# A change to a kernel

A Trainium2 kernel in raw Bass. Each change is traced through the code before it is run; then its result is given, and at the end why.

## The inputs

From the reference program:

~~~python
D_MODEL = 1024
BATCH = 1
SEQ = 256
DEPTH = 1
N_MEM = 256
SB_HEADS = 8
SB_HEAD_DIM = 64
SB_WIDTH = SB_HEADS * SB_HEAD_DIM
ML_HEADS = 4
ML_HEAD_DIM = 128
ML_WIDTH = ML_HEADS * ML_HEAD_DIM
ML_CONV = 4
ML_CHUNK = 128
XA_HEADS = 4
XA_HEAD_DIM = 128
XA_WIDTH = XA_HEADS * XA_HEAD_DIM
N_BRANCH = 3
D_FF = 2816
FF_CONV = 3
Q_BLOCK = 128
EPS = 1e-6
IN_SIZES = (SB_WIDTH, SB_WIDTH, SB_WIDTH, ML_WIDTH, ML_WIDTH, ML_WIDTH, ML_WIDTH,
            ML_HEADS, ML_HEADS, XA_WIDTH, N_BRANCH * D_MODEL)
IN_TOTAL = sum(IN_SIZES)
DEPTH_2 = 2
MEM_LEN = 256
HG_HEADS = 8
HG_KDIM = 128
HG_VDIM = 128
HG_QK_W = HG_HEADS * HG_KDIM
HG_WIDTH = HG_HEADS * HG_VDIM
HG_CHUNK = 64
MLA_HEADS = 8
MLA_NOPE = 64
MLA_ROPE = 32
MLA_VDIM = 64
MLA_WIDTH = MLA_HEADS * MLA_VDIM
MLA_Q_RANK = 256
MLA_KV_RANK = 128
ROPE_THETA = 10000.0
MEM_HEADS = 4
MEM_HDIM = 128
MEM_WIDTH = MEM_HEADS * MEM_HDIM
MIX_WIDTH = HG_WIDTH + MLA_WIDTH + MEM_WIDTH
IN_WIDTH = sum(IN_SIZES_2)
RMS_EPS = 1e-6
def setup_inputs(seed=0):
    out = dict(first_inputs(seed))
    for name, value in second_inputs(seed + 1).items():
        if name != "x":
            out[name + "_2"] = value
    return out
def setup_inputs(seed=0):
    import zlib
    import numpy as np
    out = dict(_drawn_inputs(seed))
    spreads = {}
    factors = {'g_mix': 3.499,
     'ml_conv_b': 8.0,
     'ml_b_i': 64.0,
     'ml_g_out': 8.0,
     'g_mem': 8.0,
     'xa_g_q': 8.0,
     'xa_g_k': 8.0,
     'g_ffn': 3.784,
     'ff_conv_b': 7.596,
     'mem_2': 6.149,
     'hgrn_lb_logits_2': 4.042,
     'hgrn_out_norm_2': 8.0,
     'mla_q_norm_2': 8.0,
     'mla_kv_norm_2': 8.0,
     'w_mla_uq_2': 4.52,
     'w_mla_uk_2': 5.019,
     'w_mla_uv_2': 2.892,
     'w_mem_k_2': 6.875,
     'w_mem_v_2': 5.94}
    for name, (base, spread) in spreads.items():
        noise = np.random.default_rng([zlib.crc32(name.encode()), seed]).standard_normal(out[name].shape)
        drawn = base * np.exp(spread * noise) if base else spread * noise
        out[name] = __import__('jax').numpy.asarray(drawn.astype(out[name].dtype))
    for name, factor in factors.items():
        out[name] = (out[name] * factor).astype(out[name].dtype)
    return out
~~~

## The kernel

This version passes the check below. Parts that the changes do not touch are left out, as marked.

~~~python
import contextlib
import math
import numpy as np
import concourse.bass as bass
from concourse import mybir
F32 = mybir.dt.float32
F32R = mybir.dt.float32r
U32 = mybir.dt.uint32
I32 = mybir.dt.int32
ALU = mybir.AluOpType
ACT = mybir.ActivationFunctionType
AX = mybir.AxisListType
P = 128
SEQ, DM = 256, 1024
NB = SEQ // P
KT = DM // P
EPS, LN_EPS, NEG = 1e-6, 1e-5, -1e30
# ... lines 18 to 20 left out
ML_H, ML_D = 4, 128
XA_H, XA_D = 4, 128
D_FF = 2816
FT = D_FF // P
HG_H, HG_D = 8, 128
MLA_H, NOPE, ROPE = 8, 64, 32
QK_D = NOPE + ROPE
Q_RANK, KV_RANK = 256, 128
TRI = P + P + P
HALVES = (64, 32, 16, 8, 4, 2, 1)
SMALL = HALVES[2:]
def constants():
    i, j = np.arange(P)[:, None], np.arange(P)[None, :]
    upto = (i <= j).astype(np.float32)
    every = np.ones((P, P), np.float32)
    none = np.zeros((P, P), np.float32)
    inv = 1.0 / (np.float32(10000.0) ** (np.arange(0, ROPE, 2, dtype=np.float32) / np.float32(ROPE)))
    pick = np.zeros((P, ML_H, P), np.float32)
    for h in range(ML_H):
        pick[h, h] = -1.0
    node = lambda h: (i % 32 // (2 * h) == np.arange(32)[None, :] // (2 * h))
    masks = [node(h) & (i % (2 * h) < h) & (np.arange(32)[None, :] % (2 * h) >= h) for h in SMALL]
    masks.append(i % 32 == np.arange(32)[None, :])
# ... lines 44 to 58 stand in the diff
        at[name] = (n, n + a.shape[1])
        n += a.shape[1]
    tree = np.zeros((P, NB, 1 + len(HALVES), P), np.float32)
    tree[:, 0, 0] = (i > j)
    tree[:, 1, 0] = (i <= j)
    for n_, h in enumerate(HALVES):
# ... lines 65 to 68 left out
    table = np.concatenate([np.asarray(a, np.float32) for a in parts.values()], 1)
    return np.ascontiguousarray(table), at, np.ascontiguousarray(tree.reshape(P, -1))
CONST, CONST_AT, TREE = constants()
# ... lines 72 to 225 left out
        self.mla_ptk = new("mla_ptk")
        self.mla_y = new("mla_y")
        self.mla_g = new("mla_g")
        self.mla_yh = new("mla_yh")
        self.mla_yl = new("mla_yl")
        self.hg_l = new("hg_l")
        self.hg_n = new("hg_n")
        self.hg_x = new("hg_x")
        self.hg_u = new("hg_u")
        self.hg_v = new("hg_v")
        self.hg_f = new("hg_f")
# ... lines 237 to 263 left out
UNITS = 8
def stack_kernel(nc, a, out):
    groups = [((None, name), ps) for name, ps in block1_groups(a)]
    for L in range(LAYERS):
# ... lines 268 to 277 left out
        elif key[1] in ("hgout1", "memg"):
# ... lines 279 to 289 left out
    with ctx:
# ... lines 291 to 295 left out
        act_hi = sb("act_hi", [P, KT, SEQ], F32R)
        act_lo = sb("act_lo", [P, KT, SEQ], F32R)
        y_hi = sb("y_hi", [P, FT, SEQ], F32R)
        y_lo = sb("y_lo", [P, FT, SEQ], F32R)
        tree = sb("tree_r", [P, NB, 1 + len(HALVES), P], F32R)
        X = sb("X", [P, NB, DM])
        const = sb("const", [P, CONST.shape[1]])
# ... lines 303 to 306 left out
        cur = sb("cur", [P, 4 + 2 * KT])
# ... lines 308 to 316 left out
        mix = ctx.enter_context(nc.psum_tensor("mix", [P, 4, 512], F32))
# ... lines 318 to 320 left out
        ident, ones = cst("ident"), cst("ones")
        tri = cst("tri").rearrange("p (b t) -> p b t", b=NB)
        pick = cst("pick").rearrange("p (h m) -> p h m", h=ML_H)
        level = cst("level").bitcast(U32).rearrange("p (l t) -> p l t", t=32)
        def ar(at, *dims):
            v = arena[:, at:at + math.prod(dims)]
            if len(dims) == 2:
                return v.rearrange("p (a b) -> p a b", b=dims[1])
            if len(dims) == 3:
                return v.rearrange("p (a b c) -> p a b c", b=dims[1], c=dims[2])
            return v
# ... lines 332 to 335 left out
        def f32(v):
            return v.bitcast(F32)
# ... lines 338 to 342 left out
            def link(ins):
                count[0] += 1
                ins.then_inc(sem, 1)
                eng.wait_ge(sem, count[0])
# ... lines 347 to 349 left out
        def out_of(name, L):
            g = place[L, name]
            return evac[g % 2], g // 2 + 1
        def bank(name, L=None):
            return proj[place[L, name] % 2][:, :, :]
        def tiles(name, L=None):
            return bank(name, L).rearrange("p b (j t) -> p (b j) t", t=SEQ)
        def stage(n, L):
            return s.mixed, n if L is None else STAGES1 + STAGES2 * L + n
        def pieces_until(name, L):
            return min(number[L, name][-1] + SPLIT, len(pieces))
        def ahead_of(name, L, n):
            return min(number[L, name][n] + SPLIT, len(pieces))
        MEM = ar(4096, NB, DM)
        XN = ar(6144, NB, DM)
        QK, QKV = ar(0, 16, P), ar(2048, NB, 512)
        QK_SQ, QKT, XP, XPT = ar(3072, 16, P), ar(5120, 8, SEQ), ar(3072, 8, SEQ), ar(7168, 8, SEQ)
        SBQK, SBV = ar(9216, 8, SEQ), ar(11264, NB, 512)
        SBA, SBB = ar(0, 4, TRI), ar(1536, 4, TRI)
        PRE, CV = ar(12288, 8, SEQ), ar(14336, 8, SEQ)
        MLV = ar(4096, NB, ML_H, ML_D + 1)
        MLO = ar(5136, NB, ML_H, ML_D)
        MLD, MLW = ar(0, 4, TRI), ar(1536, 4, TRI)
        MLH, MLSQ = ar(3072, 8, P), ar(6160, 8, P)
        MLY = ar(7184, NB, ML_H, ML_D)
        ROWS = [ar(8208 + 256 * n, SEQ) for n in range(4)]
        GATE, MERGED, GTMP = ar(9232, NB, DM), ar(11280, NB, DM), ar(0, NB, 512)
        FU = [ar(n * 1024, 4, SEQ) for n in range(2)]
        FG = [ar(2048 + n * 512, 2, SEQ) for n in range(2)]
        MEM2_AT = {None: ar(14336, NB, DM), 0: ar(12288, NB, DM)}
        CK = ar(0, NB, Q_RANK + KV_RANK + ROPE)
        MQT, MGT, MKT, MV = ar(4096, 4, SEQ), ar(1024, 4, SEQ), ar(10240, 4, SEQ), ar(11264, NB, 512)
        MP, MPT = ar(6144, 8, SEQ), ar(8192, 8, SEQ)
        LQ, LK = ar(1024, NB, MLA_H, QK_D), ar(2560, NB, MLA_H, QK_D)
        LV, LGT = ar(4096, NB, 512), ar(5120, 4, SEQ)
# ... lines 385 to 392 stand in the diff
        LNG, LNB = ar(12288, DM), ar(13312, DM)
        LF_hi = y_hi[:, 0:8, :].rearrange("p k t -> p (k t)").rearrange("p (b d) -> p b d", b=NB)
        LF_lo = y_lo[:, 0:8, :].rearrange("p k t -> p (k t)").rearrange("p (b d) -> p b d", b=NB)
        C_hi, C_lo = y_hi[:, 8:11, :], y_lo[:, 8:11, :]
        MEM_hi, MEM_lo = y_hi[:, 14:22, :], y_lo[:, 14:22, :]
        STG8, STG44, STG10, STG16 = arena[0:8, 14336:15360], arena[0:44, 15360:15872], arena[0:10, 15872:16000], arena[0:16, 16000:16128]
        TREE_IN = ar(12288, 2048)
        def halves(mul, u, i):
            l = 4 * (u % 2) + i
            half = P if l == 0 else HALVES[l - 1]
            heads = slice(u // 2 * 2, u // 2 * 2 + 2)
            z = HZ[u % 2][:, i, :, :].rearrange("p h t -> p (h t)").rearrange("p (n s x) -> p n s x", s=2, x=half)
            k, q = HKT[:, heads, :], HQT[:, heads, :]
            kq = bass.AP(tensor=k.tensor, offset=k.offset, ap=[k.ap[0], [2 * half, SEQ // half], [q.offset - k.offset + half, 2], [1, half]])
# ... lines 407 to 409 left out
        def both(v, b_step, n):
            return bass.AP(tensor=v.tensor, offset=v.offset, ap=[v.ap[0], [TRI, 2], [b_step, 2], [1, n]])
        block = ctx.enter_context(nc.Block())
        @block.sync
        def _(sp):
            sp.dma_start(const[:, 0:P], a["const"][:, 0:P]).then_inc(s.ident_in, 16)
            for b in range(NB):
                sp.dma_start(MEM[:, b, :], a["mem"][0, b * P:(b + 1) * P]).then_inc(s.mem_in, 16)
            for c, loads in enumerate(pieces):
# ... lines 419 to 428 left out
            for c in range(2):
                cols = slice(c * 512, (c + 1) * 512)
# ... lines 431 to 434 left out
        def _(pool):
# ... lines 436 to 443 left out
            pool.wait_ge(s.ml_s, 1)
            pool.dma_start(MEM2_AT[None], mem2).then_inc(s.mem2_in, 16)
            for L in range(LAYERS):
                if L + 1 < LAYERS:
# ... lines 448 to 453 stand in the diff
                pool.dma_start(LNB[:, :], a["ln_b_2"][L:L + 1, :].to_broadcast([P, DM])).then_inc(s.ln_in, 16)
        @block.tensor
        def _(pe):
            mm = nc.tensor.matmul
            def project(name, L, hi, lo, tile0=0, ready=None, part=None, half=None):
                g, ps, at = place[L, name], shape[L, name], number[L, name]
                begin_at, end_at = part or (0, len(ps))
                if g >= 2 and begin_at == 0:
                    pe.wait_ge(evac[g % 2], g // 2)
                o_feature, o_token = tiles(name, L), bank(name, L)
                total = sum(piece_dims(loads)[0] for loads in ps)
                seen = sum(piece_dims(loads)[0] for loads in ps[:begin_at])
                k0 = tile0 + seen
                for n in range(begin_at, end_at):
                    loads = ps[n]
                    slot = at[n] % SPLIT
                    pe.wait_ge(s.w_lo, at[n] + 1)
                    k, cols = piece_dims(loads)
                    if ready is not None:
                        ready(seen + k)
                    wh = whi[slot][:, 0:k * cols].rearrange("p (k c) -> p k c", c=cols)
                    wl = wlo[slot][:, 0:k * cols].rearrange("p (k c) -> p k c", c=cols)
                    last = None
                    if name.rstrip("0123456789") in FEATURE_MAJOR:
                        for j in range(cols // P):
                            o = o_feature[:, j, :]
                            for i in range(k):
                                begin, end = seen + i == 0, seen + i == total - 1
                                wc = slice(j * P, (j + 1) * P)
                                mm(o, wh[:, i, wc], hi[:, k0 + i, :], start=begin and j % 2 == 0, stop=False, skip_group_check=True)
                                mm(o, wh[:, i, wc], lo[:, k0 + i, :], start=False, stop=False, skip_group_check=True)
                                last = mm(o, wl[:, i, wc], hi[:, k0 + i, :], start=False, stop=end, skip_group_check=True)
                    else:
                        for b in range(NB):
                            o = o_token[:, b, 0:cols]
                            tb = slice(b * P, (b + 1) * P)
                            for i in range(k):
                                begin, end = seen + i == 0, seen + i == total - 1
                                mm(o, hi[:, k0 + i, tb], wh[:, i, :], start=begin, stop=False)
                                mm(o, hi[:, k0 + i, tb], wl[:, i, :], start=False, stop=False)
                                last = mm(o, lo[:, k0 + i, tb], wh[:, i, :], start=False, stop=end)
                            if half is not None and n == len(ps) - 1 and b == 0:
                                last.then_inc(half, 1)
                    last.then_inc(s.w_used, 1)
                    k0 += k
                    seen += k
# ... lines 500 to 524 left out
            def values(V, W, heads):
                for hh, h in enumerate(heads):
                    o = mix[64 * (h % 2):64 * (h % 2) + 64, 0, (hh // 2) * SEQ:(hh // 2 + 1) * SEQ]
                    mm(o, V[:, 0, h * 64:(h + 1) * 64], W[:, hh, 0:SEQ], start=True, stop=False)
                    last = mm(o[:, P:SEQ], V[:, 1, h * 64:(h + 1) * 64], W[:, hh, SEQ:TRI], start=False, stop=True)
                return last
# ... lines 531 to 535 left out
            pe.wait_ge(*stage(1, None))
# ... lines 537 to 539 left out
            pe.wait_ge(*stage(2, None))
# ... lines 541 to 543 left out
            pe.wait_ge(*stage(3, None))
# ... lines 545 to 550 left out
            nc.tensor.transpose(mix[:, 2, 16:32], STG16, ident[0:16, 0:16]).then_inc(s.par_t, 1)
# ... lines 552 to 567 left out
            for grp, more in enumerate((("mlq", "mlk"), ("mlv", "mlo"))):
# ... lines 569 to 571 left out
                else:
                    pe.wait_ge(*stage(4, None))
# ... lines 574 to 589 left out
                values(SBV, SBA, range(4 * grp, 4 * grp + 4)).then_inc(s.sb_y, 1)
# ... lines 591 to 594 left out
            pe.wait_ge(*stage(5, None))
# ... lines 596 to 604 left out
            mm(mix[:, 2, 4:8], tri[:, 1, P:SEQ], LF[:, 1, :], start=False, stop=True).then_inc(s.ml_rows, 1)
# ... lines 606 to 633 left out
            pe.wait_ge(*stage(6, None))
# ... lines 635 to 656 left out
            project("down0", None, y_hi, y_lo, ready=lambda k: pe.wait_ge(s.ff_l, (k + 1) // 2))
            project("down1", None, y_hi, y_lo, part=(0, 5))
            def layer(L):
# ... lines 660 to 672 left out
                else:
                    pe.wait_ge(*stage(STAGES2, L - 1))
# ... lines 675 to 688 left out
                pe.wait_ge(*stage(2, L))
# ... lines 690 to 694 left out
                pe.wait_ge(*stage(3, L))
# ... lines 696 to 702 left out
                project("hgf0", L, act_hi, act_lo)
# ... lines 704 to 706 left out
                for n, src in enumerate((LQ, LK)):
                    for h in range(MLA_H):
                        if n and h % 2 == 0:
                            pe.wait_ge(s.mla_tk, 8 * L + h // 2 + 1)
                        for b in range(NB):
                            last = nc.tensor.transpose(mix[0:QK_D, h // 2, (h % 2) * SEQ + b * P:(h % 2) * SEQ + (b + 1) * P], src[:, b, h, :], ident)
                        if h % 2:
                            last.then_inc(s.mla_t, 1)
                project("hgf1", L, act_hi, act_lo)
                def scores(grp):
                    for hh in range(4):
                        q, k = LQT[0:QK_D, 4 * grp + hh, :], LKT[0:QK_D, 4 * grp + hh, :]
                        mm(mix[:, hh, 0:P], q[:, 0:P], k[:, 0:P], start=True, stop=True)
                        last = mm(mix[:, hh, P:TRI], q[:, P:SEQ], k, start=True, stop=True)
                    last.then_inc(s.mla_s, 1)
                def turn_shares(grp):
                    pe.wait_ge(s.mla_p, 2 * L + grp + 1)
                    for hh in range(4):
                        for c in range(3):
                            last = nc.tensor.transpose(mix[:, hh, c * P:(c + 1) * P], LS[:, hh, c * P:(c + 1) * P], ident)
                    last.then_inc(s.mla_pt, 1)
                pe.wait_ge(s.mla_tk, 8 * L + 8)
                scores(0)
                project("hgq1", L, act_hi, act_lo)
                turn_shares(0)
# ... lines 732 to 738 stand in the diff
                project("hgi0", L, act_hi, act_lo, part=(2, 4))
                project("hgi1", L, act_hi, act_lo, part=(0, 2))
# ... lines 741 to 763 stand in the diff
                        o = mix[:, n % 2, :]
                        levels = tree[:, b, 4 * four:4 * four + 4, :].rearrange("p l t -> p (l t)")
                        mm(o, LF_hi[:, b, h * P:(h + 1) * P], levels, start=True, stop=False)
                        mm(o, LF_lo[:, b, h * P:(h + 1) * P], levels, start=False, stop=True).then_inc(s.hg_d, 1)
                def products(u):
# ... lines 769 to 775 left out
                    for hd in range(2):
# ... lines 777 to 787 left out
                        for l in ((3,) if four == 0 else (4, 5, 6, 7, 8)):
# ... lines 789 to 791 left out
                            for b in range(NB):
                                for j in range(4):
                                    t = slice(b * P + 32 * j, b * P + 32 * j + 32)
# ... lines 795 to 798 left out
                def outputs(p):
# ... lines 800 to 805 left out
                    for hd in range(2):
                        h = 2 * p + hd
                        o = pair_bank(p)[:, 0, hd * SEQ:(hd + 1) * SEQ]
                        mm(o, HV[:, 0, h * P:(h + 1) * P], AT[:, h, 0:SEQ], start=True, stop=False)
                        last = mm(o[:, P:SEQ], HV[:, 1, h * P:(h + 1) * P], AT[:, h, SEQ:TRI], start=False, stop=True)
                    last.then_inc(s.hg_o, 1)
                def squares(p):
                    pe.wait_ge(s.hg_sq, 4 * L + p + 1)
# ... lines 814 to 829 stand in the diff
                        project("mlaout1", L, y_hi, y_lo, 8, part=(0, 1))
                    products(u)
                squares(2)
                project("mlaout1", L, y_hi, y_lo, 8, part=(1, 2))
                outputs(3)
                project("hgout0", L, y_hi, y_lo, ready=y_ready, part=(0, 1))
                squares(3)
                project("hgout0", L, y_hi, y_lo, ready=y_ready, part=(1, 3))
                project("hgout1", L, y_hi, y_lo, part=(0, 1))
                project("hgout0", L, y_hi, y_lo, ready=y_ready, part=(3, 4))
                project("hgout1", L, y_hi, y_lo, part=(1, 4), half=s.tok_half)
# ... lines 841 to 845 left out
        def _(act):
            fn = nc.scalar.activation
            split = [0]
            def split_until(n):
                while split[0] < n:
                    c = split[0]
                    act.wait_ge(w_loaded[c % SLOTS], loaded[c])
                    if c >= SPLIT:
                        act.wait_ge(s.w_used, c - SPLIT + 1)
                    w = dims[c][0] * dims[c][1]
                    fn(whi[c % SPLIT][:, 0:w], raw[c % SLOTS][:, 0:w], ACT.Copy).then_inc(s.w_hi, 1)
                    split[0] += 1
            def leave(name, L, dst, func=ACT.Copy):
                split_until(pieces_until(name, L))
                act.wait_ge(*done(name, L))
                if name.rstrip("0123456789") in FEATURE_MAJOR:
                    src = tiles(name, L)
                else:
                    src = bank(name, L)[:, :, 0:piece_dims(shape[L, name][0])[1]]
                fn(dst, src, func).then_inc(out_of(name, L)[0], 1)
# ... lines 866 to 873 left out
            def turned(what, L, n, dst, scale, at=0):
# ... lines 875 to 877 left out
                for k in range(at, at + n):
                    if k % 2 == 0:
                        act.wait_ge(s.tr_done, banks + k // 2 + 1)
                    fn(dst[:, k, :], mix[:, k // 2, (k % 2) * SEQ:(k % 2 + 1) * SEQ], ACT.Copy, scale=scale(k)).then_inc(s.tr_hi, 1)
# ... lines 882 to 888 left out
            def attend_turned(i, PT):
                for h in range(4):
                    act.wait_ge(s.at_t, 4 * i + h + 1)
                    fn(PT[:, 2 * h:2 * h + 2, :], mix[:, h, :].rearrange("p (m t) -> p m t", m=2), ACT.Copy).then_inc(s.at_tk, 1)
            def attend_out(i, PB, y0, gated):
                for n in range(2):
# ... lines 895 to 900 left out
                    fn(y_hi[:, y0 + 2 * n:y0 + 2 * n + 2, :], src, ACT.Copy).then_inc(s.at_yh, 1)
# ... lines 902 to 919 left out
            act.wait_ge(*stage(1, None))
# ... lines 921 to 928 left out
            act.dma_start(const[:, P:], a["const"][:, P:]).then_inc(s.consts, 16)
# ... lines 930 to 945 left out
            fn(tree[:, :, :, :].rearrange("p b l t -> p (b l t)"), TREE_IN, ACT.Copy).then_inc(s.tree_ok, 1)
# ... lines 947 to 950 left out
            fn(stat[:, 112:128], stat[:, 112:128], ACT.Ln, bias=1.0).then_inc(s.lb_b, 1)
# ... lines 952 to 957 left out
            for j in range(8):
                if j % 2 == 0:
                    act.wait_ge(s.xa_t, j // 2 + 1)
                fn(QKT[:, j, :], mix[:, j // 2, (j % 2) * SEQ:(j % 2 + 1) * SEQ], ACT.Copy, scale=cols3[:, j // 4:j // 4 + 1]).then_inc(s.xa_tk, 1)
# ... lines 962 to 966 left out
            act.wait_ge(*stage(4, None))
            for grp in range(2):
# ... lines 969 to 972 left out
                fn(SBA, z, ACT.Abs, scale=SB_D ** -0.5).then_inc(s.sb_a, 1)
                act.wait_ge(s.sb_a, grp + 1)
                link(fn(SBA, SBA, ACT.Exp, scale=-1.0))
                fn(SBA, SBA, ACT.Ln, bias=1.0).then_inc(s.sb_l, 1)
# ... lines 977 to 981 left out
                fn(SBA, SBB, ACT.Exp, scale=SB_D ** -0.5).then_inc(s.sb_x, 1)
# ... lines 983 to 987 left out
                fn(y_hi[:, 4 + 2 * grp:6 + 2 * grp, :], mix[:, 0, :].rearrange("p (j t) -> p j t", t=SEQ), ACT.Copy).then_inc(s.sb_yh, 1)
# ... lines 989 to 994 left out
            fn(l8, l8, ACT.Ln, bias=1.0).then_inc(s.ml_ln, 1)
# ... lines 996 to 1001 left out
            fn(ROWS[3][0:4, :], ROWS[2][0:4, :], ACT.Exp, scale=-1.0).then_inc(s.ml_em, 1)
# ... lines 1003 to 1006 left out
            fn(MLD, MLD, ACT.Exp).then_inc(s.ml_de, 1)
# ... lines 1008 to 1014 left out
            act.wait_ge(*stage(6, None))
# ... lines 1016 to 1037 left out
            def hidden_upper(c):
                act.wait_ge(s.ff_m, c + 1)
                fn(y_hi[:, 2 * c:2 * c + 2, :], FG[c % 2], ACT.Copy).then_inc(s.ff_h, 1)
# ... lines 1041 to 1057 left out
            def layer(L):
# ... lines 1059 to 1071 left out
                split_until(ahead_of("mlag", L, 1))
                attend_out(1 + L, MP, 0, True)
                leave("mlag", L, LGT, ACT.Silu)
# ... lines 1075 to 1080 left out
                fn(stat[:, 68:70], stat[:, 64:66], ACT.Ln, bias=epsb[:, 0:1], scale=1.0 / Q_RANK)
                link(fn(stat[:, 70:72], stat[:, 66:68], ACT.Ln, bias=epsb[:, 0:1], scale=1.0 / KV_RANK))
                fn(stat[:, 68:72], stat[:, 68:72], ACT.Exp, scale=-0.5).then_inc(s.ck_ss, 1)
                for c in range(2):
                    split_until(pieces_until(f"memout{c}", L))
                turned("c", L, 3, C_hi, lambda k: cur[:, 1 + k:2 + k])
                leave("hgq0", L, HQT[:, 0:4, :])
                leave("uqa", L, LQ[:, :, :, :].rearrange("p b h d -> p b (h d)")[:, :, 0:512])
                leave("uqb", L, LQ[:, :, :, :].rearrange("p b h d -> p b (h d)")[:, :, 512:768])
                split_until(pieces_until("uk", L))
                act.wait_ge(*done("uk", L))
                for b in range(NB):
                    last = fn(LK[:, b, :, 0:NOPE], bank("uk", L)[:, b, :].rearrange("p (h d) -> p h d", h=MLA_H), ACT.Copy)
                last.then_inc(out_of("uk", L)[0], 1)
                leave("uv", L, LV)
                if L + 1 < LAYERS:
                    turned("mem2", L, KT, MEM_hi, lambda k: 1.0)
                act.wait_ge(s.mla_r, L + 1)
                leave("hgf0", L, HF[:, 0:4, :])
                def below_one(half):
                    h = slice(4 * half, 4 * half + 4)
# ... lines 1102 to 1107 stand in the diff
                        for b, cols in enumerate((slice(0, P), slice(P, TRI))):
                            n = 4 * b + hh
                            last = fn(LS[:, hh, cols], LS[:, hh, cols], ACT.Exp, bias=stat[:, 80 + n:81 + n], accum_out=stat[:, 88 + n:89 + n])
# ... lines 1111 to 1151 stand in the diff
                        fn(LF_hi[:, b, half * 512:half * 512 + 512], mix[:, 2 * half + b, :], ACT.Copy).then_inc(s.hg_lh, 1)
                def keys(b, e):
# ... lines 1154 to 1163 stand in the diff
                    return bank(f"hgo{p}", L) if p < 3 else mix[:, 0:2, :]
                def square(p):
                    act.wait_ge(s.hg_o, 4 * L + p + 1)
                    fn(pair_of(HKT, p), pair_bank(p)[:, 0, :].rearrange("p (h t) -> p h t", h=2), ACT.Square).then_inc(s.hg_sq, 1)
                def sums(p):
                    act.wait_ge(s.hg_ss, 4 * L + p + 1)
                    act.wait_ge(s.hg_w, 4 * L + p + 1)
                    fn(pair_of(HKT, p), pair_bank(p)[:, 1, :].rearrange("p (h t) -> p h t", h=2), ACT.Copy).then_inc(out_of(f"hgo{p}", L)[0], 1)
                def rounded(p):
                    act.wait_ge(s.hg_y, 4 * L + p + 1)
                    fn(pair_of(y_hi, p), pair_of(HQT, p), ACT.Copy).then_inc(s.hg_yh, 1)
                def logs(dst, src):
# ... lines 1176 to 1199 stand in the diff
                        act.wait_ge(*out_of("hgo1", L))
                        link(logs(HKT[:, 0:4, :], HKT[:, 0:4, :]))
                        roots(HKT[:, 0:4, :]).then_inc(s.hg_r, 2)
                    if u in (3, 5, 7):
                        square(u // 2 - 1)
                split_until(ahead_of("mlaout1", L, 0))
# ... lines 1206 to 1214 left out
                split_until(ahead_of("mlaout1", L, 1))
                split_until(ahead_of("hgout0", L, 0))
# ... lines 1217 to 1220 left out
                for name in ("hgout0", "hgout1"):
                    split_until(pieces_until(name, L))
                for b in range(NB):
                    act.wait_ge(s.ln_v, 2 * L + b + 1)
                    fn(stat[:, 76 + b:77 + b], stat[:, 73 + 2 * b:74 + 2 * b], ACT.Sqrt, bias=epsb[:, 1:2]).then_inc(s.ln_r, 1)
                if L + 1 < LAYERS:
                    leave("memk", L, MKT)
# ... lines 1228 to 1230 left out
        def _(dve):
            tt, ts, stt = nc.vector.tensor_tensor, nc.vector.tensor_scalar, nc.vector.scalar_tensor_tensor
            copy = nc.vector.tensor_copy
            split = [0]
            def split_until(n):
                while split[0] < n:
                    c = split[0]
                    w = dims[c][0] * dims[c][1]
                    dve.wait_ge(s.w_hi, c + 1)
                    tt(wlo[c % SPLIT][:, 0:w], raw[c % SLOTS][:, 0:w], f32(whi[c % SPLIT][:, 0:w]), ALU.subtract).then_inc(s.w_lo, 1)
                    split[0] += 1
# ... lines 1242 to 1249 left out
                    ntiles += TURN1["end"][1] + TURN2["end"][1] * L
# ... lines 1251 to 1261 left out
            def attend_shares(i, PB, scale):
                for h in range(4):
# ... lines 1264 to 1266 left out
                    ts(m, m, scale, None, ALU.mult).then_inc(s.at_m, 1)
# ... lines 1268 to 1284 left out
            def add_to_x(name, L):
# ... lines 1286 to 1289 left out
                tt(x, bank(name, L), x, ALU.add).then_inc(out_of(name, L)[0], 1)
# ... lines 1291 to 1295 left out
            dve.wait_ge(*stage(1, None))
# ... lines 1297 to 1315 left out
            tt(LBX[:, 8:16], lb[:, 1, :], lb[:, 0, :], ALU.subtract).then_inc(s.lb_a, 1)
# ... lines 1317 to 1341 left out
            ts(cos, cos, PI, -PI, ALU.min, ALU.max).then_inc(s.trig_in, 1)
# ... lines 1343 to 1348 left out
            nc.vector.tensor_reduce(stat[:, 0:16], QK_SQ, AX.X, ALU.add).then_inc(s.xa_ss, 1)
# ... lines 1350 to 1366 left out
            for grp, more in enumerate((("mlq", "mlk"), ("mlv", "mlo"))):
# ... lines 1368 to 1379 left out
                ts(SBB, z, 0.0, None, ALU.min).then_inc(s.sb_e, 1)
# ... lines 1381 to 1390 left out
            tt(IF, bank("if")[:, :, 0:8], over(rowbias[:, :], NB), ALU.add).then_inc(out_of("if", None)[0], 1)
# ... lines 1392 to 1397 left out
            ts(NLF, LF, -1.0, None, ALU.mult).then_inc(s.ml_lf, 1)
# ... lines 1399 to 1411 left out
            tt(r4[2], mix[0:4, 1, 0:SEQ], r4[0], ALU.add).then_inc(s.ml_run, 1)
# ... lines 1413 to 1424 left out
            def branch(br, c):
# ... lines 1426 to 1431 left out
                if br:
                    dve.wait_ge(*out_of(name, None))
                    tt(MERGED[:, :, cols], MERGED[:, :, cols], GTMP, ALU.add).then_inc(s.merged, 1)
# ... lines 1435 to 1451 left out
            nc.vector.tensor_reduce(stat[:, 48:56], MLSQ, AX.X, ALU.add).then_inc(s.ml_ss, 1)
# ... lines 1453 to 1458 left out
            turned("ml", None, 4, y_hi[:, 8:12, :], y_lo[:, 8:12, :], None).then_inc(s.mixed, 1)
# ... lines 1460 to 1483 left out
            def hidden_lower(c):
                dve.wait_ge(s.ff_h, c + 1)
                y = slice(2 * c, 2 * c + 2)
                tt(y_lo[:, y, :], FG[c % 2], f32(y_hi[:, y, :]), ALU.subtract).then_inc(s.ff_l, 1)
# ... lines 1488 to 1506 left out
            def layer(L):
# ... lines 1508 to 1527 left out
                ts(X[:, :, :], X[:, :, :], ALPHA, None, ALU.mult).then_inc(s.mixed, 1)
# ... lines 1529 to 1535 left out
                for b in range(NB):
                    ts(CK[:, b, 0:Q_RANK], CK[:, b, 0:Q_RANK], stat[:, 68 + b:69 + b], None, ALU.mult)
                    c = CK[:, b, Q_RANK:Q_RANK + KV_RANK]
                    last = ts(c, c, stat[:, 70 + b:71 + b], None, ALU.mult)
# ... lines 1540 to 1542 left out
                turned("c", L, 3, C_hi, C_lo, lambda k: cur[:, 1 + k:2 + k]).then_inc(s.mixed, 1)
                for name in ("hgq0", "uqa", "uqb", "uk", "uv"):
                    split_until(pieces_until(name, L))
                for name in ("uqa", "uqb", "uk"):
                    dve.wait_ge(*out_of(name, L))
                for b in range(NB):
# ... lines 1549 to 1555 left out
                    tt(t1, r[0], r[1], ALU.subtract)
                    link(tt(t2, r[2], r[3], ALU.add))
# ... lines 1558 to 1563 left out
                    tt(v[2], k1, sin, ALU.mult)
                    link(tt(v[3], k2, cos, ALU.mult))
                    tt(k1, v[0], v[1], ALU.subtract)
                    link(tt(k2, v[2], v[3], ALU.add))
                    last = copy(LK[:, b, :, NOPE:QK_D], over(t, MLA_H))
# ... lines 1569 to 1576 stand in the diff
                    nc.vector.tensor_reduce(stat[:, 80:84], LS[:, :, 0:P], AX.X, ALU.max, negate=True)
                    nc.vector.tensor_reduce(stat[:, 84:88], LS[:, :, P:TRI], AX.X, ALU.max, negate=True).then_inc(s.mla_m, 1)
                def shares(grp):
                    dve.wait_ge(s.mla_e, 2 * L + grp + 1)
                    link(nc.vector.reciprocal(stat[:, 88:96], stat[:, 88:96]))
                    tt(LS[:, :, 0:P], LS[:, :, 0:P], spread(stat[:, 88:92], P), ALU.mult)
                    tt(LS[:, :, P:TRI], LS[:, :, P:TRI], spread(stat[:, 92:96], SEQ), ALU.mult).then_inc(s.mla_p, 1)
                def latent_out(grp, signal):
                    dve.wait_ge(s.mla_y, 2 * L + grp + 1)
# ... lines 1586 to 1599 stand in the diff
                latent_out(0, s.mla_yl)
# ... lines 1601 to 1630 stand in the diff
                        dve.wait_ge(s.hg_x, 8 * L + u + 2)
                    for i in range(4):
                        last = halves(tt, u, i)
                    last.then_inc(s.hg_z, 1)
                def keep(u):
                    dve.wait_ge(s.hg_pr, 8 * L + u + 1)
                    pair = u // 2
                    heads = slice(2 * pair, 2 * pair + 2)
                    ac = AC[:, 4 * pair:4 * pair + 4, :]
                    def masked(l, src):
                        return nc.vector.copy_predicated(ac, over(level[:, l - 3, :], 4), src.rearrange("p (n t) -> p n t", n=4))
                    if u % 2 == 0:
                        copy(AT[:, heads, P:SEQ], mix[:, 2, 0:SEQ].rearrange("p (h t) -> p h t", h=2))
                        copy(both(AT[0:64, heads, 64:P], SEQ, 64), mix[0:64, 2, SEQ:512].rearrange("p (h b t) -> p h b t", h=2, b=2))
                        for n in range(2):
                            rows = slice(64 * n, 64 * n + 32)
# ... lines 1647 to 1653 left out
                def diagonal(p):
                    heads = slice(2 * p, 2 * p + 2)
                    dve.wait_ge(s.hg_cp, 8 * L + 2 * p + 2)
                    for j in range(4):
                        rows = slice(32 * j, 32 * j + 32)
# ... lines 1659 to 1664 left out
                def scaled(p):
                    dve.wait_ge(s.hg_r, 4 * L + max(p + 1, 2))
                    dve.wait_ge(s.hg_w, 4 * L + p + 1)
                    stt(pair_of(HQT, p), pair_of(HQT, p), cur[:, 0:1], pair_of(HKT, p), ALU.mult, ALU.mult).then_inc(s.hg_y, 1)
                def lower(p):
                    dve.wait_ge(s.hg_yh, 4 * L + p + 1)
                    tt(pair_of(y_lo, p), pair_of(HQT, p), f32(pair_of(y_hi, p)), ALU.subtract).then_inc(s.hg_yl, 1)
                for u in range(UNITS):
                    factors(u)
                    if u == 1:
                        dve.wait_ge(s.hg_zero, L + 1)
                    if u:
                        keep(u - 1)
# ... lines 1678 to 1684 stand in the diff
                        add_to_x("mlaout0", L)
                    if u == 4:
                        dve.wait_ge(*out_of("hgg0", L))
                        dve.wait_ge(*out_of("hgg1", L))
# ... lines 1689 to 1693 left out
                keep(UNITS - 1)
# ... lines 1695 to 1698 left out
                tt(X[:, :, 512:1024], bank("mlaout1", L), X[:, :, 512:1024], ALU.add).then_inc(out_of("mlaout1", L)[0], 1)
                scaled(2)
                split_until(ahead_of("mlaout1", L, 0))
                gated(3)
                lower(2)
                split_until(ahead_of("hgout0", L, 0))
# ... lines 1705 to 1711 left out
                if L + 1 < LAYERS:
                    copy(cur[:, 0:1], cols3[:, 3:4])
                    copy(cur[:, 1:3], cols3[:, 6:8])
                    copy(cur[:, 3:4], cols3[:, 9:10])
# ... lines 1716 to 1733 left out
                for b in range(NB):
# ... lines 1735 to 1738 left out
                    stt(x, x, stat[:, 72 + 2 * b:73 + 2 * b], LNG, ALU.subtract, ALU.mult).then_inc(s.ln_s, 1)
                    dve.wait_ge(s.ln_s, 4 * L + 2 * b + 2)
                    for c in range(2):
                        cols = slice(c * 512, (c + 1) * 512)
                        stt(X[:, b, cols], X[:, b, cols], r, LNB[:, cols], ALU.mult, ALU.add).then_inc(s.ln_x, 1)
# ... lines 1744 to 1766 left out
~~~

## The check

Each version is built for the chip and then run in the instruction-level simulator with its race detector on. The run must end, and the outputs must be finite and agree with the reference within bounds. A version can fail by a data race, a semaphore race, a deadlock, NaN or inf, wrong values, a read of memory that it has not written, or a refusal by the build. The simulator fills memory that was never written with NaN and refuses most reads of bytes that still belong to an earlier tile. The race detector takes semaphore waits and drains, with what follows from them, as order. Queue order serves between TensorE's matmuls and transposes, except in the row-tile case below; on another engine it does not order a compute instruction's write after an earlier compute instruction's read, whatever the distance. It also counts as data races, when nothing orders them, two engines on one PSUM bank and 32-partition quadrant, reads included; two matmuls from different row tiles of one tiling mode into one bank and quadrant; and two Pool instructions in which different Q7 cores both read or both write the same 16 partitions, the cores being counted from each operand's start partition. A wait on an engine's compute instruction covers its earlier compute instructions. Most reads of SBUF or PSUM bytes last written under another tensor's name are refused, padding included.

## Change 1, to the kernel above

~~~diff
--- before.py
+++ after.py
@@ -44,15 +44,15 @@
     parts = {
         "ident": np.eye(P, dtype=np.float32),
         "ones": every,
+        "hide": np.concatenate([np.where(i >= j, 0, NEG), none, np.where(i >= j, 0, NEG)], 1),
+        "level": np.stack(masks, 1).astype(np.float32).reshape(P, -1),
+        "inv": np.broadcast_to(inv.astype(np.float32), (P, ROPE // 2)),
         "tri": np.concatenate([upto, every, none, upto], 1),
         "suffix": 8.0 * (i >= j).astype(np.float32),
         "eights": 8.0 * every,
         "strict": np.concatenate([(i < j).astype(np.float32), every, (i < j).astype(np.float32)], 1),
         "causal": np.concatenate([upto, every, upto], 1),
-        "hide": np.concatenate([np.where(i >= j, 0, NEG), none, np.where(i >= j, 0, NEG)], 1),
         "pick": pick.reshape(P, -1),
-        "level": np.stack(masks, 1).astype(np.float32).reshape(P, -1),
-        "inv": np.broadcast_to(inv.astype(np.float32), (P, ROPE // 2)),
     }
     at, n = {}, 0
     for name, a in parts.items():
@@ -385,8 +385,11 @@
         LQT, LKT = ar(6144, 8, SEQ), ar(8192, 8, SEQ)
         ROT = [ar(6144 + n * 256, NB, MLA_H, ROPE // 2) for n in range(4)]
         CSQ = ar(7168, 4, 256)
-        LS, LPT, LY = ar(10240, 4, TRI), ar(11776, 4, TRI), ar(13312, 2, SEQ)
-        HF, HT, HX, HU = (ar(n * 2048, 8, SEQ) for n in range(4))
+        LS = ar(10240, 4, TRI)
+        LPT = [ar(11776, 4, TRI), ar(8192, 4, TRI)]
+        LY = [ar(13312, 2, SEQ), ar(9728, 2, SEQ)]
+        HF, HT, HL = ar(0, 8, SEQ), ar(2048, 8, SEQ), ar(6144, 8, SEQ)
+        HX = const[:, CONST_AT["tri"][0]:CONST_AT["pick"][1]].rearrange("p (h t) -> p h t", t=SEQ)
         AT, AC = ar(0, HG_H, TRI), ar(3072, 16, 32)
         HZ = [ar(4096 + n * 2048, 4, 2, SEQ) for n in range(2)]
         HQT, HKT, HV, HGT = ar(14336, 8, SEQ), ar(10240, 8, SEQ), ar(12288, NB, DM), ar(8192, 8, SEQ)
@@ -448,6 +451,7 @@
                     pool.wait_ge(*(stage(8, None) if L == 0 else stage(STAGES2, L - 1)))
                     pool.dma_start(MEM2_AT[L], mem2).then_inc(s.mem2_in, 16)
                 pool.wait_ge(s.hg_lt, 2 * L + 2)
+                pool.wait_ge(s.hg_n, L + 1)
                 nc.gpsimd.memset(arena[:, 0:3584], 0.0).then_inc(s.hg_zero, 1)
                 pool.wait_ge(s.hg_o, 4 * L + 4)
                 pool.dma_start(LNG[:, :], a["ln_g_2"][L:L + 1, :].to_broadcast([P, DM])).then_inc(s.ln_in, 16)
@@ -732,7 +736,7 @@
                 project("hgi0", L, act_hi, act_lo, part=(0, 1))
                 pe.wait_ge(s.mla_ptk, 2 * L + 1)
                 pe.wait_ge(*out_of("uv", L))
-                values(LV, LPT, range(0, 4)).then_inc(s.mla_y, 1)
+                values(LV, LPT[0], range(0, 4)).then_inc(s.mla_y, 1)
                 project("hgi0", L, act_hi, act_lo, part=(1, 2))
                 pe.wait_ge(s.mla_yl, L + 1)
                 scores(1)
@@ -741,23 +745,23 @@
                 turn_shares(1)
                 project("hgi1", L, act_hi, act_lo, part=(2, 3))
                 pe.wait_ge(s.mla_ptk, 2 * L + 2)
-                values(LV, LPT, range(4, 8)).then_inc(s.mla_y, 1)
+                values(LV, LPT[1], range(4, 8)).then_inc(s.mla_y, 1)
                 project("hgi1", L, act_hi, act_lo, part=(3, 4))
-                project("hgg0", L, act_hi, act_lo, part=(0, 3))
                 pe.wait_ge(*stage(4, L))
+                pe.wait_ge(s.hg_f, L + 1)
                 for half in range(2):
-                    pe.wait_ge(s.hg_f, 2 * L + half + 1)
                     for b in range(NB):
                         for j in range(4):
-                            last = nc.tensor.transpose(mix[:, 2 * half + b, j * P:(j + 1) * P], HF[:, 4 * half + j, b * P:(b + 1) * P], ident)
+                            last = nc.tensor.transpose(mix[:, 2 * half + b, j * P:(j + 1) * P], HL[:, 4 * half + j, b * P:(b + 1) * P], ident)
                     last.then_inc(s.hg_lt, 1)
-                    if half == 0:
-                        project("hgg0", L, act_hi, act_lo, part=(3, 4))
-                def decays(u):
+                def gates(n):
+                    project(f"hgg{n // 4}", L, act_hi, act_lo, part=(n % 4, n % 4 + 1))
+                gates(0)
+                def decays(u, begin, end):
                     pair, four = u // 2, u % 2
-                    if u % 4 == 0:
+                    if u % 4 == 0 and begin == 0:
                         pe.wait_ge(s.hg_ll, 4 * L + (4 if u else 2))
-                    for i in range(4):
+                    for i in range(begin, end):
                         n, h, b = 4 * u + i, 2 * pair + i // 2, i % 2
                         if n >= 2:
                             pe.wait_ge(s.hg_e, 32 * L + n - 1)
@@ -814,16 +818,20 @@
                     mm(pair_bank(p)[:, 1, :], ones, pair_of(HKT, p), start=True, stop=True).then_inc(s.hg_ss, 1)
                 def y_ready(k):
                     pe.wait_ge(s.hg_yl, 4 * L + k // 2)
-                decays(0)
+                decays(0, 0, 4)
                 for u in range(UNITS):
                     if u + 1 < UNITS:
-                        decays(u + 1)
+                        decays(u + 1, 0, 2)
                     if u < 4:
-                        project("hgg1", L, act_hi, act_lo, part=(u, u + 1))
+                        gates(2 * u + 1)
                     elif u < 6:
                         project("mlaout0", L, y_hi, y_lo, 8, part=(u - 4, u - 3))
                     if u in (4, 6):
                         squares(u // 2 - 2)
+                    if u + 1 < UNITS:
+                        decays(u + 1, 2, 4)
+                    if u < 3:
+                        gates(2 * u + 2)
                     if u in (3, 5, 7):
                         outputs(u // 2 - 1)
                     if u == 7:
@@ -1102,6 +1110,10 @@
                     act.wait_ge(*out_of(f"hgf{half}", L))
                     link(fn(HT[:, h, :], HF[:, h, :], ACT.Abs))
                     return fn(HT[:, h, :], HT[:, h, :], ACT.Exp, scale=-1.0)
+                def below_bound(half):
+                    h = slice(4 * half, 4 * half + 4)
+                    act.wait_ge(s.hg_u, 2 * L + half + 1)
+                    return fn(HX[:, h, :], HX[:, h, :], ACT.Exp, scale=-1.0)
                 def shares(grp):
                     act.wait_ge(s.mla_m, 2 * L + grp + 1)
                     for hh in range(4):
@@ -1111,41 +1123,35 @@
                     last.then_inc(s.mla_e, 1)
                 def shares_turned(grp):
                     act.wait_ge(s.mla_pt, 2 * L + grp + 1)
-                    fn(LPT, mix[:, 0:4, 0:TRI], ACT.Copy).then_inc(s.mla_ptk, 1)
+                    fn(LPT[grp], mix[:, 0:4, 0:TRI], ACT.Copy).then_inc(s.mla_ptk, 1)
                 def latent_out(grp):
                     act.wait_ge(s.mla_g, 2 * L + grp + 1)
-                    fn(y_hi[:, 8 + 2 * grp:10 + 2 * grp, :], LY, ACT.Copy).then_inc(s.mla_yh, 1)
+                    fn(y_hi[:, 8 + 2 * grp:10 + 2 * grp, :], LY[grp], ACT.Copy).then_inc(s.mla_yh, 1)
                 for n, dst in enumerate((LQT, LKT)):
                     for pr in range(4):
                         act.wait_ge(s.mla_t, 8 * L + 4 * n + pr + 1)
                         fn(dst[0:QK_D, 2 * pr:2 * pr + 2, :], mix[0:QK_D, pr, :].rearrange("p (h t) -> p h t", h=2), ACT.Copy).then_inc(s.mla_tk, 1)
                 below_one(0)
+                below_bound(0)
                 leave("hgf1", L, HF[:, 4:8, :])
                 link(below_one(1))
                 shares(0)
+                link(below_bound(1))
                 split_until(ahead_of("hgq1", L, 2))
                 fn(HT, HT, ACT.Ln, bias=1.0).then_inc(s.hg_l, 1)
                 shares_turned(0)
+                fn(HX, HX, ACT.Ln, bias=1.0).then_inc(s.hg_v, 1)
+                latent_out(0)
                 nc.scalar.preload_act_table(ACT.Exp)
                 leave("hgq1", L, HQT[:, 4:8, :])
-                latent_out(0)
                 split_until(ahead_of("hgi0", L, 1))
                 shares(1)
                 split_until(ahead_of("hgi1", L, 0))
+                act.wait_ge(s.mla_yl, L + 1)
+                leave("hgi0", L, HV[:, :, 0:512])
                 shares_turned(1)
                 split_until(ahead_of("hgi1", L, 2))
                 latent_out(1)
-                act.wait_ge(*stage(4, L))
-                leave("hgi0", L, HV[:, :, 0:512])
-                quarter = [slice(0, 4), slice(4, 8)]
-                for n, h in enumerate(quarter):
-                    act.wait_ge(s.hg_u, 2 * L + n + 1)
-                    last = fn(HX[:, h, :], HX[:, h, :], ACT.Exp, scale=-1.0)
-                link(last)
-                for h in quarter:
-                    fn(HX[:, h, :], HX[:, h, :], ACT.Ln, bias=1.0).then_inc(s.hg_v, 1)
-                nc.scalar.preload_act_table(ACT.Exp)
-                leave("hgi1", L, HV[:, :, 512:1024])
                 def log_forget(half):
                     act.wait_ge(s.hg_lt, 2 * L + half + 1)
                     for b in range(NB):
@@ -1154,10 +1160,10 @@
                     act.wait_ge(s.hg_n, L + 1)
                     for j in range(b, e):
                         fn(HKT[:, j, :], HKT[:, j, :], ACT.Exp, bias=cur[:, 12 + j:13 + j]).then_inc(s.hg_x, 1)
-                def weights(u):
-                    if u >= 2:
+                def weights(u, b, e):
+                    if u >= 2 and b == 0:
                         act.wait_ge(s.hg_pr, 8 * L + u - 1)
-                    for i in range(4):
+                    for i in range(b, e):
                         act.wait_ge(s.hg_d, 32 * L + 4 * u + i + 1)
                         fn(HZ[u % 2][:, :, i // 2, (i % 2) * P:(i % 2 + 1) * P], mix[:, i % 2, :].rearrange("p (l t) -> p l t", l=4), ACT.Exp).then_inc(s.hg_e, 1)
                 def pair_bank(p):
@@ -1176,24 +1182,29 @@
                     return fn(dst, src, ACT.Ln, bias=epsb[:, 0:1], scale=1.0 / HG_D)
                 def roots(dst):
                     return fn(dst, dst, ACT.Exp, scale=-0.5)
-                split_until(ahead_of("hgg0", L, 1))
+                def ahead_of_gates(n):
+                    return ahead_of(f"hgg{n // 4}", L, n % 4)
+                log_forget(0)
+                log_forget(1)
+                leave("hgi1", L, HV[:, :, 512:1024])
                 keys(0, 2)
-                log_forget(0)
-                split_until(ahead_of("hgg0", L, 2))
-                log_forget(1)
-                weights(0)
+                weights(0, 0, 4)
                 for u in range(UNITS):
                     if u + 1 < UNITS:
-                        weights(u + 1)
-                    if u < 3:
-                        split_until(ahead_of("hgg1", L, u))
-                        keys(2 * u + 2, 2 * u + 4)
-                    elif u == 3:
+                        weights(u + 1, 0, 2)
+                    if u < 4:
+                        split_until(ahead_of_gates(2 * u + 1))
+                    elif u < 6:
+                        split_until(ahead_of("mlaout0", L, u - 4))
+                    if u == 3:
                         leave("hgg0", L, HGT[:, 0:4, :], ACT.Silu)
                         leave("hgg1", L, HGT[:, 4:8, :], ACT.Silu)
                         nc.scalar.preload_act_table(ACT.Exp)
-                    elif u < 6:
-                        split_until(ahead_of("mlaout0", L, u - 4))
+                    if u + 1 < UNITS:
+                        weights(u + 1, 2, 4)
+                    if u < 3:
+                        split_until(ahead_of_gates(2 * u + 2))
+                        keys(2 * u + 2, 2 * u + 4)
                     if u in (4, 6):
                         sums(u // 2 - 2)
                     if u == 6:
@@ -1569,8 +1580,16 @@
                 last.then_inc(s.mla_r, 1)
                 if L + 1 < LAYERS:
                     turned("mem2", L, KT, MEM_hi, MEM_lo, None).then_inc(s.mem2_ok, 1)
-                for name in ("hgf0", "hgf1"):
-                    split_until(pieces_until(name, L))
+                def bound_gap(half):
+                    dve.wait_ge(*out_of(f"hgf{half}", L))
+                    h = slice(4 * half, 4 * half + 4)
+                    for j in range(4 * half, 4 * half + 4):
+                        last = ts(HX[:, j, :], HF[:, j, :], cur[:, 4 + j:5 + j], None, ALU.subtract)
+                    link(last)
+                    stt(HX[:, h, :], HX[:, h, :], -1.0, HX[:, h, :], ALU.mult, ALU.max).then_inc(s.hg_u, 1)
+                split_until(pieces_until("hgf0", L))
+                bound_gap(0)
+                split_until(pieces_until("hgf1", L))
                 def maxima(grp):
                     dve.wait_ge(s.mla_s, 2 * L + grp + 1)
                     link(stt(LS, mix[:, 0:4, 0:TRI], QK_D ** -0.5, over(cst("hide"), 4), ALU.mult, ALU.add))
@@ -1586,14 +1605,13 @@
                     y, two = slice(8 + 2 * grp, 10 + 2 * grp), slice(2 * grp, 2 * grp + 2)
                     if grp == 0:
                         dve.wait_ge(*out_of("mlag", L))
-                    tt(LY, mix[:, 0, :].rearrange("p (j t) -> p j t", t=SEQ), LGT[:, two, :], ALU.mult).then_inc(s.mla_g, 1)
+                    tt(LY[grp], mix[:, 0, :].rearrange("p (j t) -> p j t", t=SEQ), LGT[:, two, :], ALU.mult).then_inc(s.mla_g, 1)
                     dve.wait_ge(s.mla_yh, 2 * L + grp + 1)
-                    tt(y_lo[:, y, :], LY, f32(y_hi[:, y, :]), ALU.subtract).then_inc(signal, 1)
+                    tt(y_lo[:, y, :], LY[grp], f32(y_hi[:, y, :]), ALU.subtract).then_inc(signal, 1)
                 maxima(0)
+                bound_gap(1)
                 shares(0)
                 split_until(ahead_of("hgq1", L, 2))
-                dve.wait_ge(*out_of("hgf0", L))
-                dve.wait_ge(*out_of("hgf1", L))
                 dve.wait_ge(s.hg_l, L + 1)
                 link(stt(HT, HF, 0.0, HT, ALU.min, ALU.subtract))
                 split_until(ahead_of("hgq1", L, 3))
@@ -1601,30 +1619,24 @@
                 split_until(ahead_of("hgi0", L, 1))
                 maxima(1)
                 for j in range(HG_H):
-                    last = ts(HU[:, j, :], HF[:, j, :], -1.0, cur[:, 4 + j:5 + j], ALU.mult, ALU.add)
+                    last = ts(HL[:, j, :], HF[:, j, :], cur[:, 4 + j:5 + j], 0.0, ALU.subtract, ALU.min)
                 link(last)
                 shares(1)
                 split_until(ahead_of("hgi1", L, 0))
+                dve.wait_ge(s.hg_v, L + 1)
+                link(tt(HX, HX, HL, ALU.subtract))
+                tt(HL, HT, HX, ALU.add).then_inc(s.hg_f, 1)
+                split_until(ahead_of("hgi1", L, 2))
                 latent_out(1, s.mixed)
                 dve.wait_ge(*stage(4, L))
-                for half in range(2):
-                    h = slice(4 * half, 4 * half + 4)
-                    stt(HX[:, h, :], HU[:, h, :], -1.0, HU[:, h, :], ALU.mult, ALU.max).then_inc(s.hg_u, 1)
                 tt(HKT, HT, HF, ALU.subtract).then_inc(s.hg_n, 1)
-                dve.wait_ge(s.hg_n, L + 1)
-                split_until(ahead_of("hgi1", L, 2))
-                for half in range(2):
-                    h = slice(4 * half, 4 * half + 4)
-                    dve.wait_ge(s.hg_v, 2 * L + half + 1)
-                    link(stt(HU[:, h, :], HU[:, h, :], 0.0, HX[:, h, :], ALU.max, ALU.add))
-                    tt(HF[:, h, :], HT[:, h, :], HU[:, h, :], ALU.add).then_inc(s.hg_f, 1)
-                split_until(ahead_of("hgg0", L, 1))
                 for n in range(4):
                     half, b = n // 2, n % 2
                     dve.wait_ge(s.hg_lh, 4 * L + n + 1)
                     cols = slice(half * 512, half * 512 + 512)
                     tt(LF_lo[:, b, cols], mix[:, n, :], f32(LF_hi[:, b, cols]), ALU.subtract).then_inc(s.hg_ll, 1)
-                split_until(ahead_of("hgg0", L, 2))
+                def ahead_of_gates(n):
+                    return ahead_of(f"hgg{n // 4}", L, n % 4)
                 def factors(u):
                     dve.wait_ge(s.hg_e, 32 * L + 4 * u + 4)
                     if u % 2 == 0:
@@ -1678,7 +1690,7 @@
                     if u in (2, 4, 6):
                         diagonal(u // 2 - 1)
                     if u < 4:
-                        split_until(ahead_of("hgg1", L, u))
+                        split_until(ahead_of_gates(min(2 * u + 2, 7)))
                     elif u < 6:
                         split_until(ahead_of("mlaout0", L, u - 4))
                     elif u == 6:
~~~

### Trace

1. Hunks in diff order.
 - `constants()`: reorders the table. `hide`, `level` and `inv` move ahead of `tri`; `tri..pick` becomes one run.
 - Views: `HX` moves into `const`; `HL` at 6144 replaces `HU`; `LPT` and `LY` become pairs.
 - Pool: adds a wait on `hg_n` before the memset of arena 0..3584.
 - PE: `values` takes `LPT[0]`/`LPT[1]`; one `hg_f` wait per layer; transposes read `HL`; gate projections are split by `gates(n)` and `decays(u, begin, end)`.
 - ACT: adds `below_bound`, moves the `HX` Ln, `latent_out(0)` and the `hgi0` evacuation earlier, and splits `weights`.
 - DVE: adds `bound_gap`, uses `HL`, raises `hg_f` once, moves `split_until` calls.

2. Table. Columns before `tri`: 128+128+384+192+16 = 848. `tri`..`pick`: 512+128+128+384+384+512 = 2048 = 8*256, so the `HX` rearrange fits. `ident` stays at 0, matching the first DMA. The layer code printed uses `hide`, `level`, `ident` and `ones`, all outside `HX`. Left-out layer lines could read the overwritten constants; none printed does.

3. Algebra. Old: `HU` = softplus(c - HF), with HT added. New: `HX` = |HF - c|, then ln(1+exp(-HX)); `HL` = min(HF - c, 0); `HX - HL` = softplus(c - HF); `HL = HT + HX`. The value is the same, and `HF` stays whole for `tt(HKT, HT, HF, ...)`.

4. Arena overlaps.
 - `HL` 6144..8192 lies on `LQT`. Its first write follows `maxima(1)`, which waits on `mla_s` for `scores(1)`, the last reader.
 - `LPT[1]` 8192..9728 and `LY[1]` 9728..10240 lie on `LKT`, also last read by `scores(1)`; their writers wait on `mla_pt` and `mla_y`.
 - `HV[:, :, 0:512]` covers 12288..12800 and 13312..13824, over `LPT[0]` and `LY[0]`. The added `act.wait_ge(s.mla_yl, L + 1)` follows DVE's read of `LY[0]`, itself after `mla_y`; that closes the early evacuation.
 - The memset overlaps `HF`/`HT`; the added `hg_n` wait covers DVE's last read.

5. Is `bound_gap(0)` against ACT circular? ACT runs `leave("hgf0")`, the `mla_tk` copies, `below_one(0)`, then waits for `hg_u` 2L+1. DVE needs `split_until(pieces_until("hgf0", L))`, whose upper parts ACT supplied in `leave("hgf0")`, then the `hgf0` evacuation. The second half needs `hgf1` evacuated, which ACT does before `shares(0)`. No circle here; counts are 2 per layer for `hg_u`, 1 for `hg_v`.

6. Split bookkeeping. `ahead_of(name, L, n)` is `number[n] + SPLIT`. ACT's `split_until(n)` raises `w_hi` to n; DVE's piece c waits `w_hi >= c + 1`. So a DVE call reaching further than ACT's last call blocks until ACT's next split. Write q for the index of `hgq1` piece 0; the group has four pieces, so `pieces_until("hgq1")` = q+3+SPLIT.

7. ACT's new order around `latent_out(0)`:
 - `split_until(ahead_of("hgq1", L, 2))`: `w_hi` reaches q+2+SPLIT.
 - `fn(HT, HT, ACT.Ln, ...)` raises `hg_l`.
 - `shares_turned(0)`: waits `mla_pt`, no split inside.
 - `fn(HX, HX, ACT.Ln, ...)` raises `hg_v`.
 - `latent_out(0)`: `act.wait_ge(s.mla_g, 2 * L + grp + 1)`, that is `mla_g >= 1` for L = 0.
 - Only then `leave("hgq1", ...)`, whose first line `split_until(pieces_until(name, L))` takes `w_hi` to q+3+SPLIT.
 Before the change `leave("hgq1")` stood ahead of `latent_out(0)`.

8. DVE's order at the same place: `shares(0)`, `split_until(ahead_of("hgq1", L, 2))`, wait `hg_l`, the linked `stt` on `HT`, then `split_until(ahead_of("hgq1", L, 3))`, and only after it `latent_out(0, s.mla_yl)`. The second split must process c = q+2+SPLIT, with `dve.wait_ge(s.w_hi, c + 1)` = q+3+SPLIT.

9. Question: who supplies that increment? ACT stands at `mla_g >= 1` with `w_hi` = q+2+SPLIT, one short. `mla_g` is raised only by DVE's `tt(LY[grp], ...)` in `latent_out`, behind the blocked split. Each waits for the other.

10. Could ACT have split that piece earlier? Piece q+2+SPLIT needs `w_used >= q+3`, which comes only after `hgq1` piece 2. Printed earlier ACT calls name groups that PE consumes before `hgq1`; the last before is `leave("hgf1")`, reaching q-1+SPLIT. Could `min(..., len(pieces))` clip both calls to one value? No: `hgi0`, `hgi1`, `hgg0` and later groups follow, far more than SPLIT allows for; PE consumes four `hgi0` pieces, four `hgi1`, and the gates after `hgq1`, and the in-passing use shows pieces past q+3 still being prepared during these calls. A very large SPLIT would be needed to clip in layer 0, with another layer's pieces still behind it. Nothing else raises `w_hi`.

11. PE does not break it: it finishes `hgq1`, `turn_shares(0)`, perhaps `hgi0` piece 0, then `values(LV, LPT[0], ...)` raises `mla_y`. DVE is not yet waiting on that; it is held in the split.

12. Remaining places. PE's `gates(0)` needs `w_lo` past `hgg0` piece 0 = `hgi1` piece 2 + 2, while DVE split to `hgi1` piece 2 + SPLIT. The old code ran `hgg0` piece 3 between transposes with DVE at `hgg0` piece 1 + SPLIT, so SPLIT is at least 3 and this holds. In the unit loop, u=0: `decays(1,0,2)` waits `hg_e` 3 and 4, given by `weights(0, 0, 4)`; u=3: `gates(7)` and ACT's `ahead_of_gates(7)` agree; u=6: `decays(7,2,4)` follows `weights(7,0,2)`. `HX` operands start at partition 0, as do their partners.

13. Forecast. The data placement looks ordered. The moved ACT `latent_out(0)` crosses DVE's unchanged `ahead_of("hgq1", L, 3)` in the first layer on every schedule: ACT waits on `mla_g`, DVE waits on `w_hi`. The run should stop there, before any output is written.

Verdict before the run: it deadlocks (chance of passing: 4 in 100).

### Result

The version deadlocked.

~~~text
DeadlockException: Deadlock detected!
simulate(): machine quiescent with 43 timeline(s) still parked — deadlock:
  core 0 I-11214: parked on SemWait { wait: SyncWait { sync_type: semaphore, id: 113, ant_name: Some("w_hi"), wait_mode: sem_ge_imm, wait_value: Some(204), wait_reg: None }, receive_overhead_ns: 7 }
  core 0 I-4995: parked on SemWait { wait: SyncWait { sync_type: semaphore, id: 195, ant_name: Some("mla_yl"), wait_mode: sem_ge_imm, wait_value: Some(1), wait_reg: None }, receive_overhead_ns: 29 }
  core 0 I-511: parked on SemWait { wait: SyncWait { sync_type: semaphore, id: 114, ant_name: Some("w_lo"), wait_mode: sem_ge_imm, wait_value: Some(204), wait_reg: None }, receive_overhead_ns: 0 }
[cut]
~~~

## Trying a fix

Steps 7 to 9 found this. The printed `w_hi` wait for 204 fits DVE's `ahead_of("hgq1", L, 3)`; the `mla_yl` wait for 1 fits PE before `scores(1)`. ACT's wait is cut. ACT must split one piece more before `latent_out(0)`, which keeps that call early.

~~~diff
--- before.py
+++ after.py
@@ -1142,4 +1142,5 @@
                 shares_turned(0)
                 fn(HX, HX, ACT.Ln, bias=1.0).then_inc(s.hg_v, 1)
+                split_until(ahead_of("hgq1", L, 3))
                 latent_out(0)
                 nc.scalar.preload_act_table(ACT.Exp)
~~~

The added split waits only for PE to finish `hgq1` piece 3, which needs neither `mla_g` nor `mla_yl`. It gives DVE its last upper part, so DVE reaches `latent_out(0)` and raises `mla_g`. Later splits in `hgi0`, `hgi1` and the gates pair up in both layers. The remaining risk is a race or a stale read of a constant, in left-out lines or the reused regions, which the early stop hid. Chance of passing: 85 in 100.

The patched version passed the check.

The run confirms that one more ACT split before `latent_out(0)` ends the deadlock (not run on a chip). It cures the fault and keeps the call early. The forecast's "waits only for PE to finish `hgq1` piece 3" is false: the split needs `w_used` q+3, so piece 2, counted from 0, and `w_loaded`. `shares_turned(0)` already follows all of `hgq1`, so the `w_used` count is met where the added split stands. Moving `leave("hgq1", ...)` ahead would serve too, by the code (not run).

## Why change 1 failed

The rule comes from the code: `split_until` on ACT raises `w_hi` once per piece, and on DVE piece c waits for `w_hi` c + 1. Before the change, `leave("hgq1", ...)` made the needed split ahead of `latent_out(0)`.

A chip would hang too (not run). The waits are real semaphore waits, and the Trainium skill's page on debugging hangs names an unsatisfiable set of waits as a usual cause.

The trace in hindsight. Steps 7 to 9 decided it, and they hold. The message's 204 is likely the q+3+SPLIT of step 8; q and SPLIT are not printed, so it cannot be recounted.

The result settles step 10's doubt: the `min` with `len(pieces)` did not make the two calls equal. That step rested partly on an estimate, since SPLIT and the piece count are not printed. It also bears on the "perhaps" of step 11: PE likely got past `values(LV, LPT[0], ...)` to the `mla_yl` wait. The patched version shows that the layout, `HX` in `const` and the split gates, weighed in steps 2 to 5 and 12, meets the check.

To carry over. When a wait is moved ahead of a call that also feeds a shared piece counter, compare the count already produced with what the other engine demands before it raises the awaited semaphore; one piece short closes a cycle.
